# Input-norm scaling, first weight-tile split moved to GpSimd, and regrouped hi/lo matmul passes on TensorE

A Trainium2 kernel in raw Bass, reviewed for correctness before it was run.

## The reference

~~~python
import math
import jax, jax.numpy as jnp
from jax import lax
import numpy as np
D_MODEL = 1024
BATCH = 1
SEQ = 256
DEPTH = 1
DN_HEADS = 8
DN_HEAD_DIM = 128
DN_WIDTH = DN_HEADS * DN_HEAD_DIM
DN_CONV = 4
DN_CHUNK = 64
MOBA_HEADS = 8
MOBA_HEAD_DIM = 128
MOBA_WIDTH = MOBA_HEADS * MOBA_HEAD_DIM
MOBA_BLOCK = 256
MOBA_TOPK = 3
MOBA_QCHUNK = 16
REL_BUCKETS = 32
REL_MAX_DIST = 2048
N_BRANCH = 2
SPLITS = (3 * DN_WIDTH, DN_WIDTH, DN_HEADS, DN_HEADS, 3 * MOBA_WIDTH, MOBA_WIDTH, N_BRANCH * D_MODEL)
D_IN_PROJ = sum(SPLITS)
NORM_EPS = 1e-6
NEG_INF = -1e30
kernel_name = 'hybrid_deltanet_moba_block'
def rms_norm(x, w):
    xf = x.astype(jnp.float32)
    y = xf * lax.rsqrt(jnp.mean(xf * xf, axis=-1, keepdims=True) + NORM_EPS)
    return (y * w.astype(jnp.float32)).astype(x.dtype)
def l2_normalize(x):
    return x * lax.rsqrt(jnp.sum(x * x, axis=-1, keepdims=True) + NORM_EPS)
def causal_depthwise_conv(x, w):
    k_width, channels = w.shape
    return lax.conv_general_dilated(
        x, w[:, None, :].astype(x.dtype), window_strides=(1,), padding=[(k_width - 1, 0)],
        dimension_numbers=('NWC', 'WIO', 'NWC'), feature_group_count=channels)
def t5_bucket(dist):
    dist = jnp.maximum(dist, 0)
    max_exact = REL_BUCKETS // 2
    d = jnp.maximum(dist, 1).astype(jnp.float32)
    large = max_exact + (jnp.log(d / max_exact) / math.log(REL_MAX_DIST / max_exact)
                         * (REL_BUCKETS - max_exact)).astype(jnp.int32)
    large = jnp.minimum(large, REL_BUCKETS - 1)
    return jnp.where(dist < max_exact, dist, large)
def gated_delta_rule(q, k, v, g, beta):
    bsz, nh, s, dk = q.shape
    dv = v.shape[-1]
    c = DN_CHUNK
    n = s // c
    q = q * dk ** -0.5
    k_beta = k * beta[..., None]
    v_beta = v * beta[..., None]
    qc = q.reshape(bsz, nh, n, c, dk)
    kc = k.reshape(bsz, nh, n, c, dk)
    kbc = k_beta.reshape(bsz, nh, n, c, dk)
    vbc = v_beta.reshape(bsz, nh, n, c, dv)
    gc = jnp.cumsum(g.reshape(bsz, nh, n, c), axis=-1)
    tri_incl = jnp.tril(jnp.ones((c, c), dtype=bool))
    tri_strict = jnp.tril(jnp.ones((c, c), dtype=bool), -1)
    gdiff = gc[..., :, None] - gc[..., None, :]
    decay = jnp.where(tri_incl, jnp.exp(jnp.where(tri_incl, gdiff, 0.0)), 0.0)
    lower = jnp.where(tri_strict, jnp.einsum('bhnid,bhnjd->bhnij', kbc, kc) * decay, 0.0)
    eye = jnp.eye(c, dtype=jnp.float32)
    t_mat = lax.linalg.triangular_solve(eye + lower, jnp.broadcast_to(eye, lower.shape),
                                        left_side=True, lower=True, unit_diagonal=True)
    u = jnp.einsum('bhnij,bhnje->bhnie', t_mat, vbc)
    w = jnp.einsum('bhnij,bhnjd->bhnid', t_mat, kbc * jnp.exp(gc)[..., None])
    attn_intra = jnp.where(tri_incl, jnp.einsum('bhnid,bhnjd->bhnij', qc, kc) * decay, 0.0)
    q_dec = qc * jnp.exp(gc)[..., None]
    g_last = gc[..., -1]
    k_dec = kc * jnp.exp(g_last[..., None] - gc)[..., None]
    def step(state, xs):
        q_i, k_i, u_i, w_i, a_i, gl_i = xs
        v_new = u_i - jnp.einsum('bhcd,bhde->bhce', w_i, state)
        o = jnp.einsum('bhcd,bhde->bhce', q_i, state) + jnp.einsum('bhij,bhje->bhie', a_i, v_new)
        state = state * jnp.exp(gl_i)[..., None, None] + jnp.einsum('bhcd,bhce->bhde', k_i, v_new)
        return state, o
    xs = tuple(jnp.moveaxis(t, 2, 0) for t in (q_dec, k_dec, u, w, attn_intra, g_last))
    state0 = jnp.zeros((bsz, nh, dk, dv), dtype=jnp.float32)
    _, o = lax.scan(step, state0, xs)
    return jnp.moveaxis(o, 0, 2).reshape(bsz, nh, s, dv)
def moba_attention(q, k, v, rel_bias):
    bsz, nh, s, dh = q.shape
    blk = MOBA_BLOCK
    s_pad = -(-s // blk) * blk
    pad = ((0, 0), (0, 0), (0, s_pad - s), (0, 0))
    q, k, v = (jnp.pad(t.astype(jnp.float32), pad) for t in (q, k, v))
    q = q * dh ** -0.5
    nb = s_pad // blk
    k_blocks = k.reshape(bsz, nh, nb, blk, dh)
    v_blocks = v.reshape(bsz, nh, nb, blk, dh)
    q_blk = jnp.arange(s_pad, dtype=jnp.int32) // blk
    past = jnp.arange(nb, dtype=jnp.int32)[None, :] < q_blk[:, None]
    gate_scores = jnp.einsum('bhsd,bhnd->bhsn', q, k_blocks.mean(axis=3))
    gate_scores = jnp.where(past, gate_scores, NEG_INF)
    topk = min(MOBA_TOPK, nb)
    _, top_idx = lax.top_k(gate_scores, topk)
    sel_valid = jnp.arange(topk, dtype=jnp.int32)[None, :] < q_blk[:, None]
    bi = jnp.arange(bsz)[:, None, None, None]
    hi = jnp.arange(nh)[None, :, None, None]
    bias_hb = rel_bias.astype(jnp.float32).T
    offs = jnp.arange(blk, dtype=jnp.int32)
    cq = MOBA_QCHUNK
    def chunk(ci):
        start = ci * cq
        qc = lax.dynamic_slice_in_dim(q, start, cq, axis=2)
        idx = lax.dynamic_slice_in_dim(top_idx, start, cq, axis=2)
        valid = lax.dynamic_slice_in_dim(sel_valid, start, cq, axis=0)
        qpos = start + jnp.arange(cq, dtype=jnp.int32)
        k_sel = k_blocks[bi, hi, idx]
        v_sel = v_blocks[bi, hi, idx]
        s_past = jnp.einsum('bhcd,bhcrkd->bhcrk', qc, k_sel)
        kpos_past = idx[..., None] * blk + offs
        s_past = s_past + bias_hb[hi[..., None], t5_bucket(qpos[:, None, None] - kpos_past)]
        s_past = jnp.where(valid[:, :, None], s_past, NEG_INF).reshape(bsz, nh, cq, topk * blk)
        own_start = (start // blk) * blk
        k_own = lax.dynamic_slice_in_dim(k, own_start, blk, axis=2)
        v_own = lax.dynamic_slice_in_dim(v, own_start, blk, axis=2)
        dist_own = qpos[:, None] - (own_start + offs)[None, :]
        s_own = jnp.einsum('bhcd,bhkd->bhck', qc, k_own) + bias_hb[:, t5_bucket(dist_own)][None]
        s_own = jnp.where(dist_own >= 0, s_own, NEG_INF)
        p = jax.nn.softmax(jnp.concatenate([s_past, s_own], axis=-1), axis=-1)
        p_past = p[..., :topk * blk].reshape(bsz, nh, cq, topk, blk)
        p_own = p[..., topk * blk:]
        return (jnp.einsum('bhcrk,bhcrkd->bhcd', p_past, v_sel)
                + jnp.einsum('bhck,bhkd->bhcd', p_own, v_own))
    out = lax.map(chunk, jnp.arange(s_pad // cq))
    out = jnp.moveaxis(out, 0, 2).reshape(bsz, nh, s_pad, dh)
    return out[:, :, :s]
def hybrid_layer(x, norm_pre_w, w_in, b_gate, conv_w, dn_a_log, dn_dt_bias, dn_onorm_w,
                 rel_bias, w_branch, w_out, norm_post_w):
    bsz, s, d = x.shape
    h = rms_norm(x, norm_pre_w)
    proj = jnp.einsum('bsd,df->bsf', h, w_in)
    cuts = []
    acc = 0
    for size in SPLITS[:-1]:
        acc += size
        cuts.append(acc)
    qkv_a, z_a, beta_a, dec_a, qkv_b, z_b, gate_logits = jnp.split(proj, cuts, axis=-1)
    qkv_a = jax.nn.silu(causal_depthwise_conv(qkv_a.astype(jnp.float32), conv_w.astype(jnp.float32)))
    qa, ka, va = jnp.split(qkv_a, 3, axis=-1)
    heads_a = lambda t: t.reshape(bsz, s, DN_HEADS, DN_HEAD_DIM).transpose(0, 2, 1, 3)
    qa = l2_normalize(heads_a(qa))
    ka = l2_normalize(heads_a(ka))
    va = heads_a(va)
    beta = jax.nn.sigmoid(beta_a.astype(jnp.float32)).transpose(0, 2, 1)
    g = (-jnp.exp(dn_a_log.astype(jnp.float32))
         * jax.nn.softplus(dec_a.astype(jnp.float32) + dn_dt_bias.astype(jnp.float32))).transpose(0, 2, 1)
    oa = gated_delta_rule(qa, ka, va, g, beta).transpose(0, 2, 1, 3)
    oa = rms_norm(oa, dn_onorm_w).reshape(bsz, s, DN_WIDTH)
    ya = (oa * jax.nn.silu(z_a.astype(jnp.float32))).astype(x.dtype)
    qb, kb, vb = jnp.split(qkv_b, 3, axis=-1)
    heads_b = lambda t: t.reshape(bsz, s, MOBA_HEADS, MOBA_HEAD_DIM).transpose(0, 2, 1, 3)
    ob = moba_attention(heads_b(qb), heads_b(kb), heads_b(vb), rel_bias)
    ob = ob.transpose(0, 2, 1, 3).reshape(bsz, s, MOBA_WIDTH)
    yb = (ob * jax.nn.silu(z_b.astype(jnp.float32))).astype(x.dtype)
    gates = jax.nn.sigmoid((gate_logits + b_gate).astype(jnp.float32)).reshape(bsz, s, N_BRANCH, d)
    pa = jnp.einsum('bsf,fd->bsd', ya, w_branch[0]).astype(jnp.float32)
    pb = jnp.einsum('bsf,fd->bsd', yb, w_branch[1]).astype(jnp.float32)
    merged = (gates[:, :, 0] * pa + gates[:, :, 1] * pb).astype(x.dtype)
    out = jnp.einsum('bsd,de->bse', merged, w_out)
    return x + rms_norm(out, norm_post_w)
def setup_inputs(seed: int = 0) -> dict:
    key = jax.random.key(seed)
    ks = jax.random.split(key, 12)
    f32 = jnp.float32
    x = jax.random.normal(ks[0], (BATCH, SEQ, D_MODEL), f32)
    norm_pre_w = 1.0 + 0.1 * jax.random.normal(ks[1], (D_MODEL,), f32)
    w_in = jax.random.normal(ks[2], (D_MODEL, D_IN_PROJ), f32) * D_MODEL ** -0.5
    b_gate = 0.1 * jax.random.normal(ks[3], (N_BRANCH * D_MODEL,), f32)
    conv_w = jax.random.normal(ks[4], (DN_CONV, 3 * DN_WIDTH), f32) * DN_CONV ** -0.5
    dn_a_log = jnp.log(jax.random.uniform(ks[5], (DN_HEADS,), f32, minval=1.0, maxval=16.0))
    dt = jnp.exp(jax.random.uniform(ks[6], (DN_HEADS,), f32, minval=math.log(1e-3), maxval=math.log(1e-1)))
    dn_dt_bias = dt + jnp.log(-jnp.expm1(-dt))
    dn_onorm_w = 1.0 + 0.1 * jax.random.normal(ks[7], (DN_HEAD_DIM,), f32)
    rel_bias = 0.5 * jax.random.normal(ks[8], (REL_BUCKETS, MOBA_HEADS), f32)
    w_branch = jax.random.normal(ks[9], (N_BRANCH, DN_WIDTH, D_MODEL), f32) * DN_WIDTH ** -0.5
    w_out = jax.random.normal(ks[10], (D_MODEL, D_MODEL), f32) * D_MODEL ** -0.5
    norm_post_w = 1.0 + 0.1 * jax.random.normal(ks[11], (D_MODEL,), f32)
    return {'x': x, 'norm_pre_w': norm_pre_w, 'w_in': w_in, 'b_gate': b_gate, 'conv_w': conv_w,
            'dn_a_log': dn_a_log, 'dn_dt_bias': dn_dt_bias, 'dn_onorm_w': dn_onorm_w,
            'rel_bias': rel_bias, 'w_branch': w_branch, 'w_out': w_out, 'norm_post_w': norm_post_w}
def reference(x, norm_pre_w, w_in, b_gate, conv_w, dn_a_log, dn_dt_bias, dn_onorm_w,
              rel_bias, w_branch, w_out, norm_post_w):
    h = x
    for _ in range(DEPTH):
        h = hybrid_layer(h, norm_pre_w, w_in, b_gate, conv_w, dn_a_log, dn_dt_bias, dn_onorm_w,
                         rel_bias, w_branch, w_out, norm_post_w)
    return h
_drawn_inputs = setup_inputs
def setup_inputs(seed=0):
    import zlib
    import numpy as np
    out = dict(_drawn_inputs(seed))
    spreads = {}
    factors = {}
    for name, (base, spread) in spreads.items():
        noise = np.random.default_rng([zlib.crc32(name.encode()), seed]).standard_normal(out[name].shape)
        drawn = base * np.exp(spread * noise) if base else spread * noise
        out[name] = __import__('jax').numpy.asarray(drawn.astype(out[name].dtype))
    for name, factor in factors.items():
        out[name] = (out[name] * factor).astype(out[name].dtype)
    return out
~~~

## The kernel before

This version passed the check below.

Parts that the change does not touch are left out, as marked.

~~~python
from contextlib import ExitStack
import numpy as np
import concourse.bass as bass
from concourse import mybir
F32 = mybir.dt.float32
F32R = mybir.dt.float32r
ALU = mybir.AluOpType
ACT = mybir.ActivationFunctionType
AX_X = mybir.AxisListType.X
P = 128
HALF = P // 2
D = 1024
SEQ = 256
NC = SEQ // P
KT = D // P
HEADS = 8
EPS = 1e-6
NEG_INF = -1e30
BUCKETS, MAX_DIST = 32, 2048
SCALE = float(P) ** -0.5
CONV = 4
BLK = 32
NBLK = P // BLK
SLOTS = 4
LEAD = 2
WARM = 8
FIRST = "KVKKKVKKKKVVVVVV"
K_TILES = [n for n, kind in enumerate(FIRST) if kind == "K"]
V_TILES = [n for n, kind in enumerate(FIRST) if kind == "V"]
EARLY = 12
GATES_A = len(FIRST)
HEAD0 = GATES_A + EARLY
PER_HEAD = 6
GATES_B = HEAD0 + HEADS * PER_HEAD
BRANCH0 = GATES_B + 2 * KT - EARLY
OUT0 = BRANCH0 + 2 * KT
TILES = OUT0 + KT
A0, A_STRIDE = 3 * HEAD0, 3 * PER_HEAD
U0, W0, UW_STRIDE = 100, 111, 16
TOKENS = {10: 0, 16: 1, 19: 2, 22: 3, 28: 4, 30: 5, 32: 6, 34: 7}
SIM = {28: 0, 29: 1, 30: 2, 31: 3, 34: 4, 35: 5, 38: 6, 39: 7}
E0 = 26
PAIRS = BLK // 2
STEPS = 18
SUB_AT = [54, 55, 55, 57, 58, 60, 61, 63, 64, 66, 69, 69, 70, 72, 73, 75, 78, 79]
COL_Q, COL_K, COL_V, COL_ZA = 0, D, 2 * D, 3 * D
COL_BD = 4 * D
COL_B = COL_BD + 2 * HEADS
HEAD_COLS = [COL_Q, COL_V, COL_B + D, COL_B, COL_ZA, COL_B + 3 * D]
COL_VB = COL_B + 2 * D
COL_GATE = COL_B + 4 * D
R_GATE, R_PRE, R_ON, ROWS = CONV * 24, CONV * 24 + 16, CONV * 24 + 24, CONV * 24 + 25
LEVELS = [32, 64]
C_ID, C_ONE, C_TRI, C_ML = (P * i for i in range(4))
C_ALL = C_ML + P * len(LEVELS)
BIAS_W = 384
# ... lines 57 to 74 left out
def build(nc, x, norm_pre_w, w_in, b_gate, conv_w, dn_a_log, dn_dt_bias, dn_onorm_w, rel_bias, w_branch, w_out,
          norm_post_w, consts, onehot, out):
    with ExitStack() as ctx:
        def sb(name, shape, dt=F32):
            return ctx.enter_context(nc.sbuf_tensor(name, shape, dt))
        def sem(name):
            return ctx.enter_context(nc.semaphore(name))
        banks = ctx.enter_context(nc.psum_tensor("banks", [P, 8 * 512], F32))
# ... lines 83 to 157 left out
        bias_rows = nc.dram_tensor("bias_rows", [HEADS, BIAS_W], F32, kind="Internal").ap()
        g_rows = nc.dram_tensor("g_rows", [HEADS, SEQ], F32, kind="Internal").ap()
        m_blocks = nc.dram_tensor("m_blocks", [HEADS * NC, NBLK, BLK, BLK], F32, kind="Internal").ap()
        t_blocks = nc.dram_tensor("t_blocks", [HEADS * NC, NBLK, BLK, BLK], F32, kind="Internal").ap()
# ... lines 162 to 314 left out
        def _(sp):
            for c in range(NC):
                sp.dma_start(xin[:, c, :], x[0, c * P:(c + 1) * P, :]).then_inc(s_x_in[c], 16)
            sp.dma_start(cst[:, 0:P], consts[:, 0:P]).then_inc(s_ident, 16)
            sp.dma_start(rows[0:R_GATE, :], conv_w.rearrange("k (t p) -> (k t) p", p=P)).then_inc(s_rows, 16)
# ... lines 320 to 322 left out
            def load(n, t, src):
                if t % 2 == 0 and not (isinstance(n, int) and n < SLOTS):
                    sp.wait_ge(s_lo, n)
                slot = t % SLOTS
                sp.dma_start(raw[:, slot, :].rearrange("p (k n) -> p k n", k=src.shape[1]), src).then_inc(s_raw[slot], 16)
            def w_tile(col):
                return w_in[:, col:col + P].rearrange("(k p) n -> p k n", p=P)
# ... lines 330 to 364 left out
            for c in range(NC):
                for e in range(2):
                    cols = slice(512 * e, 512 * e + 512)
                    sp.wait_ge(s_o_f, 2 * c + e + 1)
                    sp.dma_start(out[0, c * P:(c + 1) * P, cols], res[:, c, cols]).then_inc(s_out, 16)
            sp.wait_ge(s_out, 32 * NC)
        @block.gpsimd
        def _(pool):
            pool.memset(relb[BUCKETS:BUCKETS + 1, :], NEG_INF).then_inc(s_relb, 1)
            pool.wait_ge(s_relb, 1)
            pool.memset(tiny[:, 8:12], -0.5).then_inc(s_pre_r, 1)
            pool.wait_ge(s_pre_r, 1)
            pool.memset(power[:, 0], 0.5).then_inc(s_power, 1)
            pool.memset(power[:, 1], -1.0).then_inc(s_power, 1)
            pool.wait_ge(s_power, 2)
            for c in range(NC):
                pool.wait_ge(s_pre_sq[c], c + 1)
                if c == 1:
                    pool.tensor_tensor(tiny[:, 1:2], tiny[:, 1:2], tiny[:, 4:5], ALU.add).then_inc(s_pre_s, 1)
                    pool.wait_ge(s_pre_s, 1)
                pool.tensor_scalar(tiny[:, c:c + 1], tiny[:, c:c + 1], 1.0 / D, EPS, ALU.mult, ALU.add).then_inc(s_pre_r, 1)
                pool.wait_ge(s_pre_r, 2 * c + 2)
                pool.tensor_tensor(tiny[:, 2 + c:3 + c], tiny[:, c:c + 1], tiny[:, 8:9], ALU.pow).then_inc(s_pre_r, 1)
                pool.wait_ge(s_pre_r, 2 * c + 3)
            pool.wait_ge(s_hi, 1)
            pool.tensor_tensor(w_lo[:, 0, D // 2:], raw[:, 0, D // 2:], w_hi[:, 0, D // 2:].bitcast(F32),
                               ALU.subtract).then_inc(s_lo, 1)
            pool.wait_ge(s_lo, 2)
            pool.memset(T_all[:], 0.0).then_inc(s_T_zero, 1)
            pool.memset(t0, 0.0).then_inc(s_t_init, 1)
            pool.wait_ge(s_t_init, 1)
            for a in range(2):
                pool.memset(sub[HALF * a:HALF * a + HALF, D + a:D + 512:BLK + 2], 1.0).then_inc(s_t_init, 1)
                pool.wait_ge(s_t_init, a + 2)
            pool.wait_ge(s_T_zero, 1)
            def norms(q):
                heads = slice(2 * q, 2 * q + 2)
                pool.wait_ge(s_ksq, 4 * q + 4)
                pool.tensor_scalar(tk[:, 0, :, heads], ssqk[:, :, heads], 0.25, EPS, ALU.mult, ALU.add).then_inc(s_nk, 1)
                pool.wait_ge(s_nk, 2 * q + 1)
                pool.tensor_tensor(tk[:, 1, :, heads], tk[:, 0, :, heads], power[:, 1], ALU.pow).then_inc(s_nk, 1)
                pool.wait_ge(s_nk, 2 * q + 2)
                pool.tensor_tensor(tab[:, 0:2, heads], tk[:, 1, :, heads], gt[:, 11, :, heads], ALU.mult).then_inc(s_sig, 1)
# ... lines 408 to 410 left out
            def value_norms(q):
                heads = slice(2 * q, 2 * q + 2)
                pool.tensor_tensor(tab[:, 2:4, heads], tk[:, 0, :, heads], power[:, 0], ALU.pow).then_inc(s_vn, 1)
                pool.wait_ge(s_vn, q + 1)
            def mask_decay(half):
                pool.wait_ge((s_E_in, s_E_in2)[half], 16)
                part = E_all[:, 4 * half:4 * half + 4].rearrange("p h c n -> p (h c) n")
                pool.affine_select(part, part, [[0, 4 * NC], [1, P]], ALU.is_ge, NEG_INF, base=0,
                                   channel_multiplier=-1).then_inc(s_Em, 1)
                pool.wait_ge(s_Em, half + 1)
            def store_blocks(half):
                pool.wait_ge(s_la, 8 * half + 8)
                for b in range(NBLK):
                    part = slice(BLK * b, BLK * b + BLK)
                    pool.dma_start(m_blocks[8 * half:8 * half + 8, b].rearrange("a r n -> r a n"),
                                   la_all[part, 4 * half:4 * half + 4, :, part].rearrange("p h c n -> p (h c) n")
                                   ).then_inc((s_M_out, s_M_out2)[half], 16)
            def load_blocks(half):
                pool.wait_ge((s_M_out, s_M_out2)[half], 16 * NBLK)
                for a in range(2):
                    lane = HALF * a + BLK * half
                    pool.dma_start(m0[lane:lane + BLK, :], m_blocks[8 * half:8 * half + 8].rearrange(
                        "a b r n -> (a b) (r n)")).then_inc((s_M_in, s_M_in2)[half], 16)
            pool.wait_ge(s_ga, 1)
            pool.tensor_scalar(gt[:, 11], gt[:, 0], -0.125, -0.125, ALU.mult, ALU.add).then_inc(s_beta, 1)
# ... lines 436 to 440 left out
            pool.wait_ge(s_gs, 2)
            pool.tensor_tensor(gt[:, 7], gt[:, 3], gt[:, 6], ALU.subtract).then_inc(s_gs, 1)
            pool.wait_ge(s_gs, 3)
            pool.tensor_tensor(gt[:, 8], gt[:, 1], gt[:, 2], ALU.add).then_inc(s_gs, 1)
# ... lines 445 to 449 left out
            pool.wait_ge(s_ga, 4)
            pool.tensor_scalar(tiny[:, 24:32], tiny[:, 16:24], -1.0, 0.0, ALU.mult, ALU.add).then_inc(s_gs, 1)
            pool.wait_ge(s_gs, 7)
            for c in range(NC):
                pool.tensor_tensor(gt[:, 7, c], gt[:, 10, c], tiny[:, 24:32], ALU.mult).then_inc(s_gs, 1)
                pool.wait_ge(s_gs, 8 + c)
            pool.wait_ge(s_brow, 1)
# ... lines 457 to 459 left out
            pool.wait_ge(s_stored, 16)
            pool.wait_ge(s_hT, KT)
            pool.dma_start(climbing, bass.AP(bias_rows.tensor, 0, [[1, P], [BIAS_W, HEADS], [1, SEQ]])).then_inc(s_climb, 16)
            pool.wait_ge(s_g_out, 16)
            for half in range(2):
                size = HEADS * SEQ // 2
                pool.dma_start(E_flat[:, size * half:size * half + size],
                               bass.AP(g_rows.tensor, size * half, [[0, P], [1, size]])
                               ).then_inc((s_E_in, s_E_in2)[half], 16)
            pool.wait_ge(s_tab, 2)
            norms(0)
# ... lines 471 to 493 left out
            def q_norm(g):
                pool.wait_ge(s_qsq, 2 * g + 2)
                pool.tensor_scalar(rnq[:, g % 2, :], ssq[:], 4 * EPS, EPS * P, ALU.add, ALU.mult).then_inc(s_rnq, 1)
                pool.wait_ge(s_rnq, g + 1)
            def o_norm(g):
                pool.wait_ge(s_so, 2 * g + 2)
                pool.tensor_tensor(so[:, 2:4], so[:, 0:2], rnq[:, g % 2, :], ALU.add).then_inc(s_f, 1)
                pool.wait_ge(s_f, 2 * g + 1)
                pool.tensor_tensor(so[:, 6:8], so[:, 2:4], tiny[:, 8:10], ALU.pow).then_inc(s_f, 1)
                pool.wait_ge(s_f, 2 * g + 2)
            q_norm(0)
            for g in range(HEADS):
                o_norm(g)
                if g + 1 < HEADS:
                    q_norm(g + 1)
            pool.memset(tiny[:, 14:15], 4 * EPS).then_inc(s_pre_c, 1)
            pool.wait_ge(s_pre_c, 1)
            for c in range(NC):
# ... lines 512 to 516 left out
                pool.tensor_tensor(tiny[:, 28 + c:29 + c], tiny[:, 28 + c:29 + c],
                                   tiny[:, 25 + 2 * c:26 + 2 * c], ALU.add).then_inc(s_o_t, 1)
                pool.wait_ge(s_o_t, 2 * c + 2)
                pool.tensor_tensor(tiny[:, 30 + c:31 + c], tiny[:, 28 + c:29 + c], tiny[:, 8:9],
                                   ALU.pow).then_inc(s_o_r, 1)
                pool.wait_ge(s_o_r, c + 1)
        @block.scalar
        def _(sa):
            ac = nc.scalar.activation
            def split_hi(n, t, turn):
                sa.wait_ge(s_raw[t % SLOTS], 16 * turn)
                if not (isinstance(n, int) and n < SLOTS):
                    sa.wait_ge(s_tile, n - SLOTS + 1)
                nc.scalar.copy(w_hi[:, t % SLOTS, :], raw[:, t % SLOTS, :]).then_inc(s_hi, 1)
            sa.wait_ge(s_x_in[0], 16)
            ac(flat_bias[:, 0:D], xin[:, 0, :], ACT.Square, accum_out=tiny[:, 0:1]).then_inc(s_pre_sq[0], 1)
            sa.wait_ge(s_x_in[1], 16)
            ac(flat_bias[:, D:D + D // 2], xin[:, 1, 0:D // 2], ACT.Square,
               accum_out=tiny[:, 1:2]).then_inc(s_pre_sq[1], 1)
            sa.wait_ge(s_pre_r, 3)
            ac(xn[:, 0, :], xin[:, 0, :], ACT.Copy, scale=tiny[:, 2:3]).then_inc(s_pre_x[0], 1)
            sa.wait_ge(s_vec, 2)
            split_hi(0, 0, 1)
            for k in range(KT):
                sa.wait_ge(s_hT, k + 1)
                ac(h_hi[:, k, :], bank[k][:, 0:SEQ], ACT.Copy, scale=vec[:, R_PRE + k:R_PRE + k + 1]).then_inc(s_h_hi, 1)
            split_hi(1, 1, 1)
            sa.wait_ge(s_bd_w, 16)
            nc.scalar.copy(wbd2[:, :, 0:2 * HEADS], wbd[:]).then_inc(s_bd_hi, 1)
            def gates(S):
                if S == 7:
                    sa.wait_ge(s_bd, 1)
                    ac(gt[:, 0], bd[:, :, 0:HEADS], ACT.Tanh, scale=0.5).then_inc(s_ga, 1)
                    sa.wait_ge(s_gv, 2)
                    ac(gt[:, 2], gt[:, 1], ACT.Abs).then_inc(s_ga, 1)
                    sa.wait_ge(s_ga, 2)
                    ac(gt[:, 3], gt[:, 2], ACT.Exp, scale=-1.0).then_inc(s_ga, 1)
                    sa.wait_ge(s_small, 32)
                    ac(tiny[:, 16:24], alog[:], ACT.Exp).then_inc(s_ga, 1)
                    sa.wait_ge(s_gs, 1)
                    ac(gt[:, 5], gt[:, 4], ACT.Ln).then_inc(s_ga, 1)
                elif S == 13:
# ... lines 559 to 565 left out
            def key_front(j, s):
                a = j % 2
                if s == 0:
                    sa.wait_ge(s_tile, K_TILES[j] + 1)
                    if j >= 2:
                        sa.wait_ge(s_kact, j - 1)
                    ac(acc[:, a, :], bank[a][:, 0:SEQ], ACT.Copy, scale=tap(CONV - 1, 1, j)).then_inc(s_tap0, 1)
                elif s == 2:
                    sa.wait_ge(s_tap, 3 * j + 3)
                    ac(tacc[:, a, :], acc[:, a, :], ACT.Tanh, scale=0.5).then_inc(s_tanh, 1)
            def key_tokens(j):
                sa.wait_ge(s_kt_p, j + 1)
                ps = bD[:, 0:256]
                for c in range(NC):
                    if j or c:
                        sa.wait_ge(s_ksq, 2 * j + c)
                    ac(junk[:, 0:P], ps[:, P * c:P * c + P], ACT.Square,
                       accum_out=ssqk[:, c, j:j + 1]).then_inc(s_ksq, 1)
                nc.scalar.copy(k0_all[:, j, :], ps[:, 0:P]).then_inc(s_k0, 1)
            def value_front(i):
                group, c = i // NC, i % NC
                sa.wait_ge(s_vg_p, i + 1)
                nc.scalar.copy(vtok_all[:, c, 512 * group:512 * group + 512],
                               ((bE, bF), (bB, bE))[group][c]).then_inc(s_vtok, 1)
            def gate_front(g):
                n = GATES_A + g if g < EARLY else GATES_B + g - EARLY
                sa.wait_ge(s_tile, n + 1)
                if g >= EARLY:
                    sa.wait_ge(s_A, g - EARLY + 1)
                ac((th_a[:, g, :] if g < KT else th_b[:, g - KT, :]), bank[n % 2][:, 0:SEQ], ACT.Tanh, scale=0.5,
                   bias=vec_half[:, R_GATE + g:R_GATE + g + 1]).then_inc(s_gate_th, 1)
            def front(h, s):
                n = HEAD0 + PER_HEAD * h + s // 3 - 1
                t, ps = s // 3 - 1, bank[n % 2][:, 0:SEQ]
                if s == 8:
                    sa.wait_ge(s_tap, 24 + 6 * h + 6)
                    ac(tacc[:], acc[:], ACT.Tanh, scale=0.5).then_inc(s_tanh, 1)
                if s % 3:
                    return
                sa.wait_ge(s_tile, n + 1)
                if t < 2:
                    if t == 0:
                        sa.wait_ge(s_kact, HEADS)
                        if h:
                            sa.wait_ge(s_act, h)
                    ac(acc[:, t, :], ps, ACT.Copy, scale=tap(CONV - 1, 2 * t, h)).then_inc(s_tap0, 1)
                elif t < 4:
                    if t == 2 and h:
# ... lines 614 to 651 left out
            def stage_w(g, s):
# ... lines 653 to 667 left out
                elif s == 8:
                    sa.wait_ge(s_v1_p, g + 1)
                    ac(v1, bE[:, 0:P], ACT.Copy, scale=tab[:, 1, g:g + 1]).then_inc(s_v1, 1)
                elif s == 11:
                    sa.wait_ge(s_oo, 2 * g + 2)
                    sa.wait_ge(s_so, 2 * g + 1)
                    ac(junk[:, 256:384], oo[:, 1, :], ACT.Square, scale=P ** -0.5,
                       accum_out=so[:, 1:2]).then_inc(s_so, 1)
                elif s == 13:
                    sa.wait_ge(s_f, 2 * g + 2)
                    for c in range(NC):
                        ac(on[:, c, :], oo[:, c, :], ACT.Copy, scale=so[:, 6 + c:7 + c]).then_inc(s_on, 1)
                elif s == 15:
                    sa.wait_ge(s_ya32, g + 1)
# ... lines 682 to 718 left out
            for b in range(2 * NC):
                sa.wait_ge(s_o_p, b + 1)
                ac(squares, bank[2 + b], ACT.Square, scale=D ** -0.5,
                   accum_out=tiny[:, 24 + b:25 + b]).then_inc(s_o_sq, 1)
                sa.wait_ge(s_o_sq, b + 1)
        @block.vector
        def _(ve):
            v = nc.vector
            def split_lo(n, t):
                ve.wait_ge(s_hi, n + 1)
                if not (isinstance(n, int) and n < SLOTS):
                    ve.wait_ge(s_tile, n - SLOTS + 1)
                cols = slice(0, D)
                v.tensor_tensor(w_lo[:, t % SLOTS, cols], raw[:, t % SLOTS, cols],
                                w_hi[:, t % SLOTS, cols].bitcast(F32), ALU.subtract).then_inc(s_lo, 1)
            v.memset(acc[:, 0, :], 0.0).then_inc(s_zero, 1)
            ve.wait_ge(s_x_in[1], 16)
            v.tensor_tensor_reduce(flat_bias[:, D + D // 2:2 * D], xin[:, 1, D // 2:],
                                   xin[:, 1, D // 2:], 1.0, 0.0, ALU.mult, ALU.add, tiny[:, 4:5]).then_inc(s_pre_sq[1], 1)
            ve.wait_ge(s_vec_p, 1)
            v.tensor_copy(vec[:], bank[7][:, 0:ROWS]).then_inc(s_vec, 1)
            ve.wait_ge(s_vec, 1)
            v.tensor_scalar(vec_half[:], vec[:], 0.5, None, ALU.mult).then_inc(s_vec, 1)
            ve.wait_ge(s_pre_r, 5)
            v.tensor_scalar(xn[:, 1, :], xin[:, 1, :], tiny[:, 3:4], None, ALU.mult).then_inc(s_pre_x[1], 1)
            def first_lo(n, half, signal):
                cols = slice(D // 2 * half, D // 2 * half + D // 2)
                ve.wait_ge(s_hi, n + 1)
                v.tensor_tensor(w_lo[:, n, cols], raw[:, n, cols], w_hi[:, n, cols].bitcast(F32),
                                ALU.subtract).then_inc(signal, 1)
            first_lo(0, 0, s_lo)
            for k in range(KT):
                ve.wait_ge(s_h_hi, k + 1)
                v.scalar_tensor_tensor(out=h_lo[:, k, :], in0=bank[k][:, 0:SEQ], scalar=vec[:, R_PRE + k:R_PRE + k + 1],
                                       in1=h_hi[:, k, :].bitcast(F32), op0=ALU.mult, op1=ALU.subtract).then_inc(s_h_lo, 1)
            ve.wait_ge(s_lo, 2)
            first_lo(1, 0, s_lo)
            first_lo(1, 1, s_lo)
            ve.wait_ge(s_bd_hi, 1)
            v.tensor_tensor(wbd2[:, :, 2 * HEADS:], wbd[:], wbd2[:, :, 0:2 * HEADS].bitcast(F32),
                            ALU.subtract).then_inc(s_bd_s, 1)
            v.tensor_scalar(won[:], vec[:, R_ON:R_ON + 1], -0.5, None, ALU.mult).then_inc(s_vec, 1)
            def gates(S):
                if S == 5:
                    ve.wait_ge(s_bd_m, 1)
                    v.tensor_copy(bd_T, bA[0:4 * HEADS, 0:SEQ]).then_inc(s_bd_t, 1)
                elif S == 7:
# ... lines 766 to 774 left out
                    ve.wait_ge(s_bias_p, 1)
                    v.tensor_copy(brow, bB[0:HEADS, 0:BIAS_W]).then_inc(s_brow, 1)
                elif S == 11:
                    ve.wait_ge(s_ga, 5)
                    ve.wait_ge(s_gs, 7)
                    for c in range(NC):
                        v.tensor_tensor(gt[:, 5, c], gt[:, 5, c], tiny[:, 24:32], ALU.mult).then_inc(s_gv, 1)
                    ve.wait_ge(s_gs, 9)
                    ve.wait_ge(s_gv, 4)
                    v.tensor_tensor(tab[:, 9:11, :], gt[:, 5], gt[:, 7], ALU.add).then_inc(s_g, 2)
                elif S == 12:
                    ve.wait_ge(s_gc_p, 1)
                    v.tensor_copy(grow[:], bB[0:HEADS, 0:SEQ]).then_inc(s_grow, 1)
                    v.tensor_copy(tab[:, 4:6, :], bA[:, 0:16].rearrange("p (c n) -> p c n", c=NC)).then_inc(s_gc, 1)
                    ve.wait_ge(s_gc, 1)
                    v.tensor_tensor(gt[:, 9, 0], bA[:, 16:24], tab[:, 4, :], ALU.subtract).then_inc(s_gc, 1)
                    v.tensor_scalar(ng[:], tab[:, 4:6, :], -1.0, None, ALU.mult).then_inc(s_gc, 1)
            def conv(ps, a, w, h, base, taps):
                for i in taps:
                    if i > 1:
# ... lines 795 to 911 left out
            def stage_u(g, s):
                U, T = u2[g % 2], T_all[:, g]
# ... lines 914 to 941 left out
            def stage_w(g, s):
# ... lines 943 to 961 left out
                elif s == 16:
                    ve.wait_ge(s_yhi_a, g + 1)
                    v.tensor_tensor(y_lo[:, 0, g:g + 1, :], one(y32[:, 0, :]),
                                    y_hi[:, 0, g:g + 1, :].bitcast(F32), ALU.subtract).then_inc(s_ylo_a, 1)
            for S in range(3 * BRANCH0):
                n, part = S // 3, S % 3
# ... lines 968 to 985 left out
            with ve.Fori(0, KT // 2) as i:
                for t in range(4):
                    split_lo(BRANCH0 + i * 4 + t + LEAD, t + LEAD)
                    d = i * 2 + t // 2
                    ve.wait_ge(s_tile, BRANCH0 + i * 4 + t + 1)
                    if t % 2 == 0:
                        ve.wait_ge(s_m_hi, d + 1)
# ... lines 993 to 995 left out
                    if t % 2:
# ... lines 997 to 999 left out
                        v.tensor_tensor(m_lo[:, bass.ds(d, 1), :], one(m32), m_hi[:, bass.ds(d, 1), :].bitcast(F32),
                                        ALU.subtract).then_inc(s_m_lo, 1)
            for k in range(KT - LEAD):
                split_lo(OUT0 + k + LEAD, k + LEAD)
            ve.wait_ge(s_post, 16)
            for c in range(NC):
                for e in range(2):
                    cols = slice(512 * e, 512 * e + 512)
                    ve.wait_ge(s_o_sq, 2 * c + e + 1)
                    v.tensor_tensor(res[:, c, cols], bank[2 + 2 * c + e], post[:, cols], ALU.mult).then_inc(s_o_w, 1)
                ve.wait_ge(s_o_w, 2 * c + 2)
                ve.wait_ge(s_o_r, c + 1)
                ve.wait_ge(s_raw[c], 16 * (TILES // SLOTS + 1))
                for e in range(2):
                    cols = slice(512 * e, 512 * e + 512)
                    v.scalar_tensor_tensor(out=res[:, c, cols], in0=res[:, c, cols], scalar=tiny[:, 30 + c:31 + c],
                                           in1=raw[:, c, cols], op0=ALU.mult, op1=ALU.add).then_inc(s_o_f, 1)
        @block.tensor
        def _(pe):
            mm = nc.tensor.matmul
            tp = nc.tensor.transpose
            pe.wait_ge(s_zero, 1)
            for n in range(WARM):
                if n == WARM - 3:
                    pe.wait_ge(s_rows, 64)
                    pe.wait_ge(s_ident, 16)
                    tp(bank[7][:, 0:ROWS], rows[0:ROWS, :], ident[0:ROWS, 0:ROWS]).then_inc(s_vec_p, 1)
                mm(bank[6][:, 0:SEQ], acc[:, 0, 0:P], acc[:, 0, :], start=True, stop=True)
            for c in range(NC):
                pe.wait_ge(s_pre_x[c], 1)
            for k in range(KT):
                if k == 7:
                    pe.wait_ge(s_vec, 1)
                for c in range(NC):
                    last = tp(bank[k][:, P * c:P * c + P], xn[:, c, P * k:P * k + P], ident)
                last.then_inc(s_hT, 1)
            def gates(S):
                if S == 4:
                    pe.wait_ge(s_bd_s, 1)
                    pe.wait_ge(s_h_lo, KT)
                    for k in range(KT):
                        for h_part in (h_hi, h_lo):
                            last = mm(bA[0:4 * HEADS, 0:SEQ], wbd2[:, k, :], h_part[:, k, :],
                                      start=k == 0 and h_part is h_hi, stop=k == KT - 1 and h_part is h_lo)
                    last.then_inc(s_bd_m, 1)
                elif S == 6:
                    pe.wait_ge(s_bd_t, 1)
                    for c in range(NC):
                        last = tp(bA[:, 256 + 4 * HEADS * c:256 + 4 * HEADS * (c + 1)], bd_T[:, P * c:P * c + P],
                                  ident[0:4 * HEADS, 0:4 * HEADS])
                    last.then_inc(s_bd_p, 1)
                    pe.wait_ge(s_hot, 32)
                    pe.wait_ge(s_relb, 1)
                    mm(bB[0:HEADS, 0:BIAS_W], relb[:], hot, start=True, stop=True).then_inc(s_bias_p, 1)
                elif S == 12:
                    pe.wait_ge(s_g, 2)
                    pe.wait_ge(s_brow, 1)
                    pe.wait_ge(s_cst, 16)
                    for c in range(NC):
                        mm(bB[0:HEADS, P * c:P * c + P], tab[:, 9 + c, :], tri, start=True, stop=True)
                    mm(bA[:, 0:16], tri, tab[:, 9:11, :], start=True, stop=True)
                    mm(bA[:, 16:32], ones, tab[:, 9:11, :], start=True, stop=True).then_inc(s_gc_p, 1)
            def third(n, t, part, right_hi, right_lo, first_tile=False, out_bank=None):
                ps = bank[t % 2 if out_bank is None else out_bank][:, 0:SEQ]
                slot = t % SLOTS
                if part == 0:
                    pe.wait_ge(s_hi, n + 1)
                    pe.wait_ge(s_lo, lo_done(n) if not isinstance(n, int) or n != 1 else 3)
                elif isinstance(n, int) and n == 1:
                    pe.wait_ge(s_lo, 4)
                for i in range(8 * part, 8 * part + 8):
                    k, which = i // 3, i % 3
                    if first_tile and which == 0:
                        pe.wait_ge(s_h_lo, max(k, 1) + 1)
                    w = (w_lo if which == 2 else w_hi)[:, slot, P * k:P * k + P]
                    r = (right_lo if which == 1 else right_hi)[:, k, :]
                    last = mm(ps, w, r, start=i == 0, stop=i == 23)
                if part == 2:
                    last.then_inc(s_tile, 1)
            def value_third(n, part):
                i, slot = V_TILES.index(n), n % SLOTS
                group, q = i // 4, i % 4
                if part == 0:
                    pe.wait_ge(s_hi, n + 1)
                    pe.wait_ge(s_lo, lo_done(n))
                for m in range(4 * part, 4 * part + 4):
                    kk, c, which = m // 6, m // 3 % 2, m % 3
                    if group == 1 and q == 0 and m == 3:
                        pe.wait_ge(s_vtok, 1)
                    left = (h_lo if which == 2 else h_hi)[:, 2 * q + kk, P * c:P * c + P]
                    right = (w_lo if which == 1 else w_hi)[:, slot, 512 * kk:512 * kk + 512]
                    last = mm(((bE, bF), (bB, bE))[group][c], left, right, start=q == 0 and kk == 0 and which == 0,
                              stop=q == 3 and kk == 1 and which == 2)
                    if q == 3 and kk == 1 and which == 2 and c == 0:
                        last.then_inc(s_vg_p, 1)
                if part == 2:
                    last.then_inc(s_tile, 1)
                    if q == 3:
                        pe.wait_ge(s_tile, n + 1)
                        pe.sem_inc(s_vg_p, 1)
            def bank_free(n):
                if n < GATES_A:
                    j = K_TILES.index(n)
                    if j >= 2:
                        pe.wait_ge(s_tap, 3 * (j - 1))
                elif n < HEAD0:
                    g = n - GATES_A
                    if g < 2:
                        pe.wait_ge(s_tap, 3 * (HEADS - 1 + g))
                    else:
# ... lines 1110 to 1127 left out
            def key_tokens(j):
# ... lines 1129 to 1131 left out
                else:
                    pe.wait_ge(s_h_lo, KT)
                for c in range(NC):
                    last = tp(bD[:, P * c:P * c + P], kT_all[:, j, P * c:P * c + P], ident)
# ... lines 1136 to 1145 left out
            def stage_a(g, s):
                p = g % 2
                q_T, v_T = act[:, p, 0, :], act[:, p, 1, :]
                if s == 11:
# ... lines 1150 to 1153 left out
                    else:
                        pe.wait_ge(s_la, 2 * HEADS)
                        pe.wait_ge(s_vtok, 4)
                    for c in range(NC):
                        last = tp(bA[:, P * c:P * c + P], v_T[:, P * c:P * c + P], ident)
# ... lines 1159 to 1214 left out
            def stage_w(g, s):
                U, at, vb, p = u2[g % 2], at2[:, g % 2], vb2[:, g % 2], g % 2
                if s == 0:
                    pe.wait_ge(s_u, 2 * g + 2)
                    pe.wait_ge(s_vb, 2 * g + 2)
                    if g == 0:
                        pe.wait_ge(s_vtok, 4)
                    mm(bE[:, 0:P], U[:, 0, :], vb[:, 0, :], start=True, stop=True).then_inc(s_v0_p, 1)
                elif s == 2:
                    pe.wait_ge(s_v0, 2 * g + 2)
                    mm(bE[:, 0:P], k0_all[:, g, :], v0d, start=True, stop=True).then_inc(s_s1_p, 1)
                    pe.wait_ge(s_A, g + 1)
                    if g:
                        pe.wait_ge(s_ya32, g)
                    mm(bF[:, 0:P], at[:, 0, :], v0, start=True, stop=True).then_inc(s_o0_p, 1)
                elif s == 4:
                    pe.wait_ge(s_s1, g + 1)
                    mm(bE[:, 0:P], kT_all[:, g, P:2 * P], s1, start=True, stop=True).then_inc(s_ks_p, 1)
                    pe.wait_ge(s_oo, 2 * g + 1)
                    mm(bF[:, P:2 * P], act[:, p, 0, P:2 * P], s1, start=True, stop=True).then_inc(s_qs_p, 1)
                elif s == 7:
                    pe.wait_ge(s_r1, g + 1)
                    mm(bE[:, 0:P], U[:, 1, :], r1, start=True, stop=True).then_inc(s_v1_p, 1)
                elif s == 9:
                    pe.wait_ge(s_v1, g + 1)
                    pe.wait_ge(s_qs, g + 1)
                    mm(bF[:, 0:P], at[:, 1, :], v1, start=True, stop=True).then_inc(s_o1_p, 1)
                elif s == 14:
                    pe.wait_ge(s_on, 2 * g + 2)
                    pe.wait_ge(s_oo, 2 * g + 2)
                    for c in range(NC):
                        last = tp(bF[:, P * c:P * c + P], on[:, c, :], ident)
                    last.then_inc(s_ot_p, 1)
            for S in range(3 * BRANCH0):
                n, part = S // 3, S % 3
                gates(S)
                if S in TOKENS:
                    key_tokens(TOKENS[S])
                if S in SIM:
                    similarity(SIM[S])
                for g in range(HEADS):
                    stage_w(g, S - W0 - UW_STRIDE * g)
                    stage_u(g, S - U0 - UW_STRIDE * g)
                    stage_a(g, S - A0 - A_STRIDE * g)
                if n < GATES_A and FIRST[n] == "V":
                    value_third(n, part)
                else:
                    if part == 0:
                        bank_free(n)
                    third(n, n, part, h_hi, h_lo, first_tile=n == 0,
                          out_bank=K_TILES.index(n) % 2 if n < GATES_A else None)
            with pe.Fori(0, KT // 2) as i:
                for t in range(4):
                    pe.wait_ge(s_m2, i * 4 + t + 1)
                    if t < 2:
                        pe.wait_ge(s_gate_th, 2 * KT - 1 + t)
                    for part in range(3):
                        if part == 2 and t < 2:
                            pe.wait_ge((s_ylo_b, s_ylo_a)[t], HEADS)
                        third(BRANCH0 + i * 4 + t, t, part, y_hi[:, 1 - t % 2], y_lo[:, 1 - t % 2])
            def out_products(k, c, e):
                for m, w in ((m_hi, w_hi), (m_hi, w_lo), (m_lo, w_hi)):
                    last = mm(bank[2 + 2 * c + e], m[:, k, P * c:P * c + P],
                              w[:, (OUT0 + k) % SLOTS, 512 * e:512 * e + 512],
                              start=k == 0 and m is m_hi and w is w_hi, stop=k == KT - 1 and m is m_lo)
                return last
            for k in range(KT - SLOTS):
                pe.wait_ge(s_hi, OUT0 + k + 1)
                pe.wait_ge(s_lo, lo_done(OUT0 + k))
                pe.wait_ge(s_m_lo, k + 1)
                for c in range(NC):
                    for e in range(2):
                        last = out_products(k, c, e)
                last.then_inc(s_tile, 1)
            for c in range(NC):
                for halves in ((range(2),) if c == 0 else ((0,), (1,))):
                    for k in range(KT - SLOTS, KT):
                        if c == 0:
                            pe.wait_ge(s_hi, OUT0 + k + 1)
                            pe.wait_ge(s_lo, lo_done(OUT0 + k))
                            pe.wait_ge(s_m_lo, k + 1)
                        for e in halves:
# ... lines 1297 to 1299 left out
_INS = ['x', 'norm_pre_w', 'w_in', 'b_gate', 'conv_w', 'dn_a_log', 'dn_dt_bias', 'dn_onorm_w', 'rel_bias',
        'w_branch', 'w_out', 'norm_post_w']
def kernel(**inputs):
# ... lines 1303 to 1307 left out
    for name, a in [(n, np.ascontiguousarray(inputs[n])) for n in _INS] + [("consts", consts), ("onehot", onehot)]:
        arrays[f"in_{name}_dram"] = a
        args.append(nc.dram_tensor(f"in_{name}_dram", a.shape, mybir.dt.from_np(a.dtype), kind="ExternalInput").ap())
    args.append(nc.dram_tensor("out_0_dram", (1, SEQ, D), F32, kind="ExternalOutput").ap())
# ... lines 1312 to 1315 left out
~~~

## The change

The change shortens the start of the kernel and relaxes what TensorE waits for. The 1/D factor of the input norm is folded into the squares, GpSimd makes both the hi and lo parts of weight tile 0, and the x transposes for row chunk 0 start before chunk 1 is normalised. Tile 0 gets its own matmul order that follows `h_hi`, `h_lo` and `w_lo` as they appear. The later tiles that go through `third` and `value_third` run as three passes (hi·hi, activation-lo, weight-lo), so the wait for `w_lo` moves to the last pass.

~~~diff
--- before.py
+++ after.py
@@ -378,19 +378,25 @@
             pool.memset(power[:, 1], -1.0).then_inc(s_power, 1)
             pool.wait_ge(s_power, 2)
             for c in range(NC):
                 pool.wait_ge(s_pre_sq[c], c + 1)
-                if c == 1:
+                if c == 0:
+                    pool.tensor_scalar(tiny[:, 0:1], tiny[:, 0:1], 1.0, EPS, ALU.mult, ALU.add).then_inc(s_pre_r, 1)
+                else:
                     pool.tensor_tensor(tiny[:, 1:2], tiny[:, 1:2], tiny[:, 4:5], ALU.add).then_inc(s_pre_s, 1)
                     pool.wait_ge(s_pre_s, 1)
-                pool.tensor_scalar(tiny[:, c:c + 1], tiny[:, c:c + 1], 1.0 / D, EPS, ALU.mult, ALU.add).then_inc(s_pre_r, 1)
+                    pool.tensor_scalar(tiny[:, 1:2], tiny[:, 1:2], 1.0, EPS, ALU.mult, ALU.add).then_inc(s_pre_r, 1)
                 pool.wait_ge(s_pre_r, 2 * c + 2)
                 pool.tensor_tensor(tiny[:, 2 + c:3 + c], tiny[:, c:c + 1], tiny[:, 8:9], ALU.pow).then_inc(s_pre_r, 1)
                 pool.wait_ge(s_pre_r, 2 * c + 3)
+            pool.wait_ge(s_raw[0], 16)
+            pool.tensor_copy(w_hi[:, 0, :], raw[:, 0, :]).then_inc(s_hi, 1)
             pool.wait_ge(s_hi, 1)
-            pool.tensor_tensor(w_lo[:, 0, D // 2:], raw[:, 0, D // 2:], w_hi[:, 0, D // 2:].bitcast(F32),
-                               ALU.subtract).then_inc(s_lo, 1)
-            pool.wait_ge(s_lo, 2)
+            for half in range(2):
+                cols = slice(D // 2 * half, D // 2 * half + D // 2)
+                pool.tensor_tensor(w_lo[:, 0, cols], raw[:, 0, cols], w_hi[:, 0, cols].bitcast(F32),
+                                   ALU.subtract).then_inc(s_lo, 1)
+                pool.wait_ge(s_lo, half + 1)
             pool.memset(T_all[:], 0.0).then_inc(s_T_zero, 1)
             pool.memset(t0, 0.0).then_inc(s_t_init, 1)
             pool.wait_ge(s_t_init, 1)
             for a in range(2):
@@ -528,19 +534,19 @@
                 if not (isinstance(n, int) and n < SLOTS):
                     sa.wait_ge(s_tile, n - SLOTS + 1)
                 nc.scalar.copy(w_hi[:, t % SLOTS, :], raw[:, t % SLOTS, :]).then_inc(s_hi, 1)
             sa.wait_ge(s_x_in[0], 16)
-            ac(flat_bias[:, 0:D], xin[:, 0, :], ACT.Square, accum_out=tiny[:, 0:1]).then_inc(s_pre_sq[0], 1)
+            ac(flat_bias[:, 0:D], xin[:, 0, :], ACT.Square, scale=D ** -0.5, accum_out=tiny[:, 0:1]).then_inc(s_pre_sq[0], 1)
             sa.wait_ge(s_x_in[1], 16)
-            ac(flat_bias[:, D:D + D // 2], xin[:, 1, 0:D // 2], ACT.Square,
+            ac(flat_bias[:, D:D + D // 2], xin[:, 1, 0:D // 2], ACT.Square, scale=D ** -0.5,
                accum_out=tiny[:, 1:2]).then_inc(s_pre_sq[1], 1)
             sa.wait_ge(s_pre_r, 3)
             ac(xn[:, 0, :], xin[:, 0, :], ACT.Copy, scale=tiny[:, 2:3]).then_inc(s_pre_x[0], 1)
             sa.wait_ge(s_vec, 2)
-            split_hi(0, 0, 1)
             for k in range(KT):
                 sa.wait_ge(s_hT, k + 1)
                 ac(h_hi[:, k, :], bank[k][:, 0:SEQ], ACT.Copy, scale=vec[:, R_PRE + k:R_PRE + k + 1]).then_inc(s_h_hi, 1)
+            sa.wait_ge(s_hi, 1)
             split_hi(1, 1, 1)
             sa.wait_ge(s_bd_w, 16)
             nc.scalar.copy(wbd2[:, :, 0:2 * HEADS], wbd[:]).then_inc(s_bd_hi, 1)
             def gates(S):
@@ -733,9 +739,9 @@
                                 w_hi[:, t % SLOTS, cols].bitcast(F32), ALU.subtract).then_inc(s_lo, 1)
             v.memset(acc[:, 0, :], 0.0).then_inc(s_zero, 1)
             ve.wait_ge(s_x_in[1], 16)
             v.tensor_tensor_reduce(flat_bias[:, D + D // 2:2 * D], xin[:, 1, D // 2:],
-                                   xin[:, 1, D // 2:], 1.0, 0.0, ALU.mult, ALU.add, tiny[:, 4:5]).then_inc(s_pre_sq[1], 1)
+                                   xin[:, 1, D // 2:], 1.0 / D, 0.0, ALU.mult, ALU.add, tiny[:, 4:5]).then_inc(s_pre_sq[1], 1)
             ve.wait_ge(s_vec_p, 1)
             v.tensor_copy(vec[:], bank[7][:, 0:ROWS]).then_inc(s_vec, 1)
             ve.wait_ge(s_vec, 1)
             v.tensor_scalar(vec_half[:], vec[:], 0.5, None, ALU.mult).then_inc(s_vec, 1)
@@ -745,9 +751,8 @@
                 cols = slice(D // 2 * half, D // 2 * half + D // 2)
                 ve.wait_ge(s_hi, n + 1)
                 v.tensor_tensor(w_lo[:, n, cols], raw[:, n, cols], w_hi[:, n, cols].bitcast(F32),
                                 ALU.subtract).then_inc(signal, 1)
-            first_lo(0, 0, s_lo)
             for k in range(KT):
                 ve.wait_ge(s_h_hi, k + 1)
                 v.scalar_tensor_tensor(out=h_lo[:, k, :], in0=bank[k][:, 0:SEQ], scalar=vec[:, R_PRE + k:R_PRE + k + 1],
                                        in1=h_hi[:, k, :].bitcast(F32), op0=ALU.mult, op1=ALU.subtract).then_inc(s_h_lo, 1)
@@ -1026,14 +1031,14 @@
                     tp(bank[7][:, 0:ROWS], rows[0:ROWS, :], ident[0:ROWS, 0:ROWS]).then_inc(s_vec_p, 1)
                 mm(bank[6][:, 0:SEQ], acc[:, 0, 0:P], acc[:, 0, :], start=True, stop=True)
             for c in range(NC):
                 pe.wait_ge(s_pre_x[c], 1)
-            for k in range(KT):
-                if k == 7:
-                    pe.wait_ge(s_vec, 1)
-                for c in range(NC):
+                for k in range(KT):
+                    if k == 7 and c == 0:
+                        pe.wait_ge(s_vec, 1)
                     last = tp(bank[k][:, P * c:P * c + P], xn[:, c, P * k:P * k + P], ident)
-                last.then_inc(s_hT, 1)
+                    if c == 1:
+                        last.then_inc(s_hT, 1)
             def gates(S):
                 if S == 4:
                     pe.wait_ge(s_bd_s, 1)
                     pe.wait_ge(s_h_lo, KT)
@@ -1058,41 +1063,55 @@
                     for c in range(NC):
                         mm(bB[0:HEADS, P * c:P * c + P], tab[:, 9 + c, :], tri, start=True, stop=True)
                     mm(bA[:, 0:16], tri, tab[:, 9:11, :], start=True, stop=True)
                     mm(bA[:, 16:32], ones, tab[:, 9:11, :], start=True, stop=True).then_inc(s_gc_p, 1)
-            def third(n, t, part, right_hi, right_lo, first_tile=False, out_bank=None):
+            def first_tile():
+                ps = bank[0][:, 0:SEQ]
+                order = ("hh0 hh1 lh0 hh2 lh1 hh3 lh2 hl0 hh4 lh3 hl1 hh5 lh4 hl2 hh6 lh5 hl3 hh7 lh6 lh7 "
+                         "hl4 hl5 hl6 hl7").split()
+                pe.wait_ge(s_hi, 1)
+                pe.wait_ge(s_h_lo, 1)
+                for i, which in enumerate(order):
+                    k = int(which[2])
+                    if which[0] == "l":
+                        pe.wait_ge(s_h_lo, k + 1)
+                    else:
+                        pe.wait_ge(s_h_hi, k + 1)
+                    if which[1] == "l":
+                        pe.wait_ge(s_lo, 1 + k // 4)
+                    last = mm(ps, (w_lo if which[1] == "l" else w_hi)[:, 0, P * k:P * k + P],
+                              (h_lo if which[0] == "l" else h_hi)[:, k, :], start=i == 0, stop=i == 23)
+                last.then_inc(s_tile, 1)
+            def third(n, t, part, right_hi, right_lo, out_bank=None):
                 ps = bank[t % 2 if out_bank is None else out_bank][:, 0:SEQ]
                 slot = t % SLOTS
                 if part == 0:
                     pe.wait_ge(s_hi, n + 1)
-                    pe.wait_ge(s_lo, lo_done(n) if not isinstance(n, int) or n != 1 else 3)
-                elif isinstance(n, int) and n == 1:
-                    pe.wait_ge(s_lo, 4)
-                for i in range(8 * part, 8 * part + 8):
-                    k, which = i // 3, i % 3
-                    if first_tile and which == 0:
-                        pe.wait_ge(s_h_lo, max(k, 1) + 1)
-                    w = (w_lo if which == 2 else w_hi)[:, slot, P * k:P * k + P]
-                    r = (right_lo if which == 1 else right_hi)[:, k, :]
-                    last = mm(ps, w, r, start=i == 0, stop=i == 23)
+                elif part == 2:
+                    pe.wait_ge(s_lo, lo_done(n))
+                for k in range(KT):
+                    w = (w_lo if part == 2 else w_hi)[:, slot, P * k:P * k + P]
+                    r = (right_lo if part == 1 else right_hi)[:, k, :]
+                    last = mm(ps, w, r, start=part == 0 and k == 0, stop=part == 2 and k == KT - 1)
                 if part == 2:
                     last.then_inc(s_tile, 1)
             def value_third(n, part):
                 i, slot = V_TILES.index(n), n % SLOTS
                 group, q = i // 4, i % 4
                 if part == 0:
                     pe.wait_ge(s_hi, n + 1)
+                elif part == 2:
                     pe.wait_ge(s_lo, lo_done(n))
-                for m in range(4 * part, 4 * part + 4):
-                    kk, c, which = m // 6, m // 3 % 2, m % 3
-                    if group == 1 and q == 0 and m == 3:
-                        pe.wait_ge(s_vtok, 1)
-                    left = (h_lo if which == 2 else h_hi)[:, 2 * q + kk, P * c:P * c + P]
-                    right = (w_lo if which == 1 else w_hi)[:, slot, 512 * kk:512 * kk + 512]
-                    last = mm(((bE, bF), (bB, bE))[group][c], left, right, start=q == 0 and kk == 0 and which == 0,
-                              stop=q == 3 and kk == 1 and which == 2)
-                    if q == 3 and kk == 1 and which == 2 and c == 0:
-                        last.then_inc(s_vg_p, 1)
+                for kk in range(2):
+                    for c in range(NC):
+                        if group == 1 and q == 0 and part == 0 and kk == 0 and c == 1:
+                            pe.wait_ge(s_vtok, 1)
+                        left = (h_lo if part == 1 else h_hi)[:, 2 * q + kk, P * c:P * c + P]
+                        right = (w_lo if part == 2 else w_hi)[:, slot, 512 * kk:512 * kk + 512]
+                        last = mm(((bE, bF), (bB, bE))[group][c], left, right, start=q == 0 and kk == 0 and part == 0,
+                                  stop=q == 3 and kk == 1 and part == 2)
+                        if q == 3 and kk == 1 and part == 2 and c == 0:
+                            last.then_inc(s_vg_p, 1)
                 if part == 2:
                     last.then_inc(s_tile, 1)
                     if q == 3:
                         pe.wait_ge(s_tile, n + 1)
@@ -1255,22 +1274,24 @@
                 for g in range(HEADS):
                     stage_w(g, S - W0 - UW_STRIDE * g)
                     stage_u(g, S - U0 - UW_STRIDE * g)
                     stage_a(g, S - A0 - A_STRIDE * g)
-                if n < GATES_A and FIRST[n] == "V":
+                if n == 0:
+                    if part == 0:
+                        first_tile()
+                elif n < GATES_A and FIRST[n] == "V":
                     value_third(n, part)
                 else:
                     if part == 0:
                         bank_free(n)
-                    third(n, n, part, h_hi, h_lo, first_tile=n == 0,
-                          out_bank=K_TILES.index(n) % 2 if n < GATES_A else None)
+                    third(n, n, part, h_hi, h_lo, out_bank=K_TILES.index(n) % 2 if n < GATES_A else None)
             with pe.Fori(0, KT // 2) as i:
                 for t in range(4):
                     pe.wait_ge(s_m2, i * 4 + t + 1)
                     if t < 2:
                         pe.wait_ge(s_gate_th, 2 * KT - 1 + t)
                     for part in range(3):
-                        if part == 2 and t < 2:
+                        if part == 0 and t < 2:
                             pe.wait_ge((s_ylo_b, s_ylo_a)[t], HEADS)
                         third(BRANCH0 + i * 4 + t, t, part, y_hi[:, 1 - t % 2], y_lo[:, 1 - t % 2])
             def out_products(k, c, e):
                 for m, w in ((m_hi, w_hi), (m_hi, w_lo), (m_lo, w_hi)):
~~~

## The check

The check is the build for the chip, then a run in the instruction-level simulator with its race detector on. The run must end, and the outputs must be finite and agree with the reference within bounds. The ways it can end:

A. it passes
B. a data race: two accesses to the same memory (SBUF, PSUM or DRAM) that nothing orders, a PSUM bank conflict among them
C. a semaphore race: a wait that different increments can meet, or an increment or clear that is not ordered with a wait and can change what the wait sees
D. deadlock or hang: instructions wait on each other for ever, whether the build finds the cycle, the simulator stops, or the run times out
E. NaN or inf turns up in an output or on the way
F. wrong values: finite, but they differ from the reference by more than the check allows
G. a read of memory that was never written or still holds another tile's data, or an access out of bounds
H. the build refuses the kernel: no space, an operand or instruction that the hardware rules do not allow, or a check of the builder such as low-precision accumulation
I. the chip stops the program with an error

## The review, before the run

**Tile 0 split, `s_hi`.** GpSimd now writes `w_hi[:, 0, :]` after `pool.wait_ge(s_raw[0], 16)` and makes increment 1. ACT makes increment 2 in `split_hi(1, 1, 1)`, behind the new `sa.wait_ge(s_hi, 1)`, so the two engines' increments are ordered. GpSimd waits for `s_hi` itself before it reads `w_hi` back. That wait is needed, because the Trainium skill ("GPSIMD Engine Reference") says consecutive Pool instructions are no barrier between cores.

**`s_lo` count.** GpSimd makes 1 and 2, with a wait after each. DVE waits `ve.wait_ge(s_lo, 2)` and then makes 3 and 4. The total of 4 is unchanged, so SP's `sp.wait_ge(s_lo, n)` at n=4 still means tiles 0 and 1 are split before raw slots 0 and 1 are reloaded. The removed DVE `first_lo(0, 0, s_lo)` is replaced exactly.

**Norm.** ACT squares with scale 1/32, which gives x²/1024. The DVE half uses `1.0 / D`, and GpSimd then adds only EPS. `s_pre_r` runs 1 (memset), 2, 3, 4, 5 against waits 2, 3, 4, 5. Both halves of chunk 1 carry the same factor.

**Transposes.** With c outside, `s_hT` rises only at c=1, when both halves of bank k are written. The `s_vec` wait guards bank 7 at its first overwrite (c=0, k=7). Within each bank the write order is still c=0 then c=1, so the written-bits behave as before.

**`first_tile`.** The order string holds hh0–7, lh0–7 and hl0–7, 24 in all, with start at i=0 and stop at 23. It writes bank 0, whose last reader is DVE's `h_lo[0]`; `pe.wait_ge(s_h_lo, 1)` covers it. Each operand is waited for: `s_h_hi` k+1, `s_h_lo` k+1, and `s_lo` 1 + k//4, which matches the 512-column halves. lh7 waits for `s_h_lo` 8, so bank 1 and the value banks are free before tiles 1 and 2. `s_tile` rises once for n=0, and parts 1 and 2 do nothing.

**`third` and `value_third`.** Parts 0 and 1 read only `w_hi`; part 2 reads `w_lo` after `lo_done(n)`. `s_tile` follows part 2, so the rewrite of a slot still follows DVE's split transitively. Each value bank gets its start at kk=0, part 0. The bE reuse keeps `pe.wait_ge(s_vtok, 1)`. `s_vg_p` fires on the last c=0 matmul and the `s_tile`/`sem_inc` pair is unchanged.

**Branch loop.** Part 0 now reads `y_hi` of all eight heads, and the `s_ylo_*` wait moves to part 0 to cover it. PE signals nothing between the old and new wait positions, so no cycle is added.

**Least trust.** Two things rest on code not shown.
- GpSimd's `memset(T_all[:])` and `memset(t0, …)` used to follow ACT's and DVE's normalisation of `xin` through `s_hi`/`s_lo`. They no longer do, and would race only if those buffers share space with `xin`.
- PE knows DVE's progress one tile later than before in parts 1 and 2. The visible stages and `bank_free` carry explicit waits (`s_tap`, `s_v0`, `s_s1`, `s_oo`, `s_ya32`). With LEAD 2, `s_lo` never covered recent bank readers.

The copy on GpSimd must round to float32r as ACT's copy did. GpSimd already wrote half of `w_lo`, which feeds the same matmuls, so the output type should be accepted.

Chances: A 84%, B 6%, C 2%, D 2%, E 0.5%, F 3%, G 0.5%, H 1.5%, I 0.5%.

Forecast: A

## The result

The version passed the check. It also gave the right result on a Trainium2 chip.

## Which parts matter

Each of these was run through the same check:

- the change without its part at lines 382 to 392 (from `if c == 1:`) of the kernel before: deadlocked ("DeadlockException: Deadlock detected! / simulate(): machine quiescent with 10 timeline(s) still parked — deadlock: /   core 0 I-1510: parked on SemWait { wait: SyncWait { sync_type: semaphore, id: 155, ant_name: Some("s_lo"), wait_mode: sem_ge_imm, wait_value: Some(2), wait_reg: None }, receive_overhead_ns: 11 }")
- the change without its part at lines 1067 to 1094 (from `pe.wait_ge(s_lo, lo_done(n) if not isinstance(n, int) or n != 1 else 3`) of the kernel before: passed the check

## Why

**`s_hi` has two producers, kept in order.** GpSimd makes the first increment with `pool.tensor_copy(w_hi[:, 0, :], raw[:, 0, :]).then_inc(s_hi, 1)`. ACT's first is in `split_hi(1, 1, 1)`, behind `sa.wait_ge(s_hi, 1)`. Without that wait, tile 1's increment could satisfy waits meant for tile 0 (not run).

**The run without the GpSimd part decides that this part is needed.** With the old GpSimd lines back, ACT's `sa.wait_ge(s_hi, 1)` stands before its first `s_hi` increment. GpSimd's `pool.wait_ge(s_hi, 1)` stands before its only `s_lo` increment. No other visible code raises `s_hi` to 1, so both wait for ever.

DVE's `ve.wait_ge(s_lo, 2)`, after its `h_lo` loop, then gets nothing. The tool names a wait on `s_lo` for 2. By the code it is DVE's, since the other visible waits for 2 lie behind `s_hi` waits. Even with `s_hi` satisfied, `s_lo` would stop at 1, because DVE's `first_lo(0, 0, s_lo)` is gone. That variant also divides by D twice, which the deadlock hides.

**`s_lo` counts and halves.** GpSimd makes 1 and 2, then DVE makes 3 and 4. `pe.wait_ge(s_lo, 1 + k // 4)` matches the halves: k 0–3 are columns 0–511, the rest need 2.

**Bank 7 during the transposes.** TensorE formerly waited for both `s_pre_x` first. The second comes from DVE after its copy out of bank 7, so the `s_vec` wait was then redundant. Now chunk 0 starts after ACT's `xn[:, 0, :]` alone, and `if k == 7 and c == 0:` guards the only early overwrite. Columns 0–127 cover the 121 columns DVE copies. A guard at c == 1 would race (not run). `s_hT` rises only at c == 1, when both halves are written.

**Tile 0's bank.** Bank 0 was last read for `h_lo[0]`, and `pe.wait_ge(s_h_lo, 1)` comes before the first matmul. The order list holds each of the 24 products once, and `s_tile` rises once.

**Branch loop.** Part 0 now reads all eight heads of `y_hi`, and part 1 all of `y_lo`. The wait moved to `if part == 0 and t < 2:`. `y_hi` is covered because the `y_lo` subtract itself waits for it, as the visible line with `s_yhi_a` shows for branch a; branch b's lines are left out. Left at part 2, the wait would come after those reads (not run).

**Numbers.** D is 1024, so `D ** -0.5` is 1/32 and `1.0 / D` is also a power of two. All three partial sums carry the same factor. Had DVE kept 1.0, half of chunk 1's sum would be 1024 times too large (not run).

**The regrouping of the later tiles is not needed for correctness.** Without its part at lines 1067 to 1094 the version passed. The old interleaving and the three-pass order both hold here. The dropped `n == 1` cases in `third` were never reached, because `FIRST[1]` is "V".

**Not settled.** Buffer placement, `lo_done` and `bank_free` lie partly or wholly in left-out lines. The full pass shows no race from the earlier `T_all` and `t0` memsets, but not whether separate memory or another wait is the reason. No timing is shown, so no speed gain is established.

## On a chip

A Trainium2 run also gave the right result, so GpSimd's copy into `w_hi` is good enough there. One right run does not prove order under every timing. The waits between dependent GpSimd instructions should stay: "GPSIMD Engine Reference" in the Trainium skill says consecutive Pool instructions are no barrier between its cores. The stale read it names is of partitions that a different core wrote, though, and the copy and subtracts here work on the same partitions, so that page alone does not show that these waits are needed.

## The review in hindsight

The forecast was right. The deciding step was the count of `s_hi` and `s_lo` across engines: GpSimd makes `s_hi` 1 and ACT makes 2 behind `sa.wait_ge(s_hi, 1)`, while `s_lo` stays at four for tiles 0 and 1. The run without the GpSimd part confirms that these counts carry the version, because it deadlocks on `s_lo`.

The doubt about `T_all` and `t0` was fair: the change does remove the order that once put those memsets after the normalising reads of `xin`, and the placement was not visible. The full run reports no race.

The worry that TensorE learns of DVE's progress later was also answered. The version passes both with the new placement of the `s_lo` waits in `third` and `value_third` and with the old one put back.

One point was thin. The review said the `s_vec` wait guards bank 7 at c=0, k=7, but not that it had been redundant and is now the only order for that overwrite. DVE's program order, with `s_vec` before `s_pre_x[1]`, shows it.

## What to carry to other kernels

When a producer moves to another engine, recount each semaphore it fed and, where a wait is meant for the new one's increments alone, chain the remaining producers behind it; here the change without its GpSimd part deadlocked on `s_lo`. When a consumer is allowed to start earlier, look for waits that were redundant before and now carry the order alone. When accumulating products are regrouped, list what each pass now reads and move the waits to the first read.
